# A change to a kernel

A Trainium2 kernel in Tile for eight cores. Each change is traced through the code before it is run; then its result is given, and at the end why.

## The inputs

From the reference program:

~~~python
D_MODEL = 1024
BATCH = 1
SEQ = 1024
DEPTH = 1
RET_HEADS = 4
RET_HEAD_DIM = 128
RET_WIDTH = RET_HEADS * RET_HEAD_DIM
RET_CHUNK = 128
ROPE_BASE = 10000.0
SGU_GROUPS = 4
SGU_GROUP_DIM = 128
SGU_WIDTH = SGU_GROUPS * SGU_GROUP_DIM
SGU_CHUNK = 128
MIX_WIDTH = RET_WIDTH + SGU_WIDTH
PROJ_WIDTH = 4 * RET_WIDTH + 2 * SGU_WIDTH
D_FF = 2816
CONV_WIDTH = 3
EPS = 1e-6
kernel_name = "hymba_style_retention_sgu_convffn"
_first_inputs = setup_float32
_narrow_inputs = setup_float32
~~~

The reference program's inputs, by name, type and shape, before any split over the cores:

~~~text
x: bfloat16 [1, 1024, 1024]
mix_norm_g: bfloat16 [1, 1024]
w_in: bfloat16 [1, 1024, 3072]
ret_norm_g: bfloat16 [1, 512]
sgu_ln_g: bfloat16 [1, 4, 128]
sgu_ln_b: bfloat16 [1, 4, 128]
sgu_w_s: bfloat16 [1, 4, 128, 128]
sgu_b_s: bfloat16 [1, 4, 128]
w_out: bfloat16 [1, 1024, 1024]
ffn_norm_g: bfloat16 [1, 1024]
w_up: bfloat16 [1, 1024, 5632]
conv_w: bfloat16 [1, 3, 5632]
conv_b: bfloat16 [1, 5632]
w_down: bfloat16 [1, 2816, 1024]
final_norm_g: bfloat16 [1024]
~~~

## The kernel

This version passes the check below.

~~~python
import numpy as np
import ml_dtypes
from concourse import bass, mybir
from concourse.libnrt import PhysicalAddress, get_dma_mask_from_physical, logical_to_physical_core_id
BF = mybir.dt.bfloat16
F32 = mybir.dt.float32
ACT = mybir.ActivationFunctionType
ALU = mybir.AluOpType
EPS = 1e-6
GROUPS = [list(range(8))]
POOL = [mybir.EngineType.Pool]
GRP = [(0, 3), (3, 3), (6, 3), (9, 2)]
SND = [(0, 4), (4, 4), (8, 2), (10, 1)]
def input_shard_spec():
    return {
        "x": (None, ("core_a", "core_b"), None),
        "ret_norm_g": (None, "hbm"),
        "sgu_ln_g": (None, "hbm", None),
        "sgu_ln_b": (None, "hbm", None),
        "sgu_w_s": (None, "hbm", None, None),
        "sgu_b_s": (None, "hbm", None),
    }
def _tables():
    C = 128
    lg = np.log(1.0 - np.power(2.0, -5.0 - np.arange(4)))
    pos = np.arange(C)
    diff = pos[:, None] - pos[None, :]
    dm = np.where(diff >= 0, np.exp(lg[:, None, None] * np.maximum(diff, 0)[None]), 0.0)
    sc = 128.0 ** -0.5
    maskT = np.transpose(dm, (2, 0, 1)) * sc
    kd = np.exp(lg[:, None] * (C - 1.0 - pos)[None]) * sc
    qd = np.exp(lg[:, None] * (pos + 1.0)[None])
    cd = np.exp(lg * C)
    inv = np.power(10000.0, -np.arange(64) / 64)
    ang = np.arange(1024)[:, None] * inv[None, :]
    cos, sin = np.cos(ang), np.sin(ang)
    tb = np.zeros((8, 128, 768))
    tf = np.zeros((8, 128, 152))
    for n in range(8):
        p, hf = n // 2, n % 2
        hs = [2 * hf, 2 * hf + 1]
        for s in range(2):
            chunk = 2 * p + (hf if s == 0 else 1 - hf)
            odd = chunk % 2
            rs = slice(chunk * 128, chunk * 128 + 128)
            o = s * 192
            tb[n, :, o:o + 64] = cos[rs]
            tb[n, :, o + 64:o + 128] = -sin[rs]
            tb[n, :, o + 128:o + 192] = sin[rs]
            tf[n, :, 148 + 2 * s] = odd
            tf[n, :, 149 + 2 * s] = 1.0 if (not odd and p > 0) else 0.0
            for i, h in enumerate(hs):
                tf[n, :, s * 2 + i] = kd[h] * (1.0 if odd else cd[h]) * cd[h] ** (-2.0 * p)
                tf[n, :, 4 + s * 2 + i] = 0.0 if odd else kd[h] * cd[h] ** (1.0 - 2.0 * p)
                tf[n, :, 8 + s * 2 + i] = qd[h] * cd[h] ** (2.0 * p - 2.0 + odd)
        tb[n, :, 384:640] = maskT[:, hs, :].reshape(128, 256)
        tb[n, :, 640:768] = np.triu(np.ones((128, 128)))
        for R in range(8):
            tf[n, :, 12 + R] = 1.0 if (R % 2 == hf and R // 2 < p) else 0.0
        tf[n, :, 20:148] = (np.arange(128)[:, None] % 64 == np.arange(128)[None, :] % 64)
    return tb.reshape(1024, 768), tf.reshape(1024, 152)
def _phys(arm, r):
    lg = arm.logical % 128
    return logical_to_physical_core_id(lg - lg % 8 + r, arm.node_id_4, trn_type="TRN2")
def _send(cc, arm, dst_rank, out_ap, in_ap, sem):
    dst = _phys(arm, dst_rank)
    mask = get_dma_mask_from_physical(arm.pa.phys, dst)
    pa = PhysicalAddress.from_phys(dst)
    cc.remote_dma(out_ap, in_ap, remote_sem=sem, pid=pa.pnc, routing_id=pa.rid, dma_engine_mask=mask)
def _nmask(arm, src_rank, dst_rank):
    return bin(get_dma_mask_from_physical(_phys(arm, src_rank), _phys(arm, dst_rank))).count("1")
def kernel(tc, ins, outs):
    nc = tc.nc
    x, out = ins["x"], outs[0]
    bf16 = ml_dtypes.bfloat16
    tb_np, tf_np = _tables()
    ident_d = nc.inline_tensor(np.eye(128).astype(bf16), name="c_ident")
    tb_d = nc.inline_tensor(tb_np.astype(bf16), name="c_tb")
    tf_d = nc.inline_tensor(tf_np.astype(np.float32), name="c_tf")
    w_in, w_out, w_up, w_down = ins["w_in"][0], ins["w_out"][0], ins["w_up"][0], ins["w_down"][0]
    ENG = mybir.EngineType
    with tc.sbuf_pool(name="sb", bufs=1) as sb, tc.psum_pool(name="ps", bufs=1) as ps, \
            nc.allow_low_precision(reason="bf16 intermediates"), nc.allow_non_contiguous_dma(reason="params"):
        def T(name, shape, dt=BF, **kw):
            return sb.tile(shape, dt, name=name, **kw)
        def PT(name, shape=(128, 512), dt=F32, tag="bank"):
            return ps.tile(list(shape), dt, name=name, tag=tag, bufs=6 if tag == "bank" else 2)
        tall = T("tall", [128, 8, 256])
        prc = T("prc", [128, 2, 512])
        HT = T("HT", [128, 2, 8, 130])
        hrc = T("hrc", [128, 16])
        ra = [T("ra%d" % g, [128, n, 128]) for g, (_, n) in enumerate(SND)]
        oall = [T("oall%d" % h, [128, 7, 512]) for h in range(2)]
        shared = [tall[:], prc[:], HT[:, 1], hrc[:]] + [t[:] for t in ra] + [oall[0][:], oall[1][:]]
        with tc.collective(replica_groups=GROUPS, shared_outs=shared, sems=11) as cc, \
                tc.manual_schedule(engines={ENG.PE, ENG.Pool}):
            sems = cc.sems
            ident = T("ident", [128, 128])
            mrow = T("mrow", [8, 128])
            nc.scalar.dma_start(out=mrow[:], in_=ins["mix_norm_g"][0].rearrange("(k p) -> k p", p=128))
            nc.scalar.dma_start(out=ident[:], in_=ident_d[:, :])
            pid = nc.sync.partition_id()
            hf = pid % 2
            xs = [T("xs%d" % s, [128, 1024]) for s in range(2)]
            nc.sync.dma_start(out=xs[1][:], in_=x[0, bass.ds((1 - hf) * 128, 128), :])
            nc.sync.dma_start(out=xs[0][:], in_=x[0, bass.ds(hf * 128, 128), :])
            w_in_v = w_in.rearrange("(k p) (s n) -> p k s n", p=128, n=512)
            SEC = [(1, 2), (0, 5), (3, 4)]
            win = [T("win%d" % i, [128, 8, 2, 256], tag="w8", bufs=6) for i in range(3)]
            for i in range(3):
                for kk in range(2):
                    ks = slice(kk * 4, kk * 4 + 4)
                    for q in range(2):
                        nc.sync.dma_start(out=win[i][:, ks, q, :], in_=w_in_v[:, ks, SEC[i][q], bass.ds(hf * 256, 256)])
            gpid = nc.gpsimd.partition_id()
            ghf = gpid % 2
            tf = T("tf", [128, 152], F32)
            tb = T("tb", [128, 768])
            nc.gpsimd.dma_start(out=tf[:], in_=tf_d[bass.ds(gpid * 128, 128), :])
            nc.gpsimd.dma_start(out=tb[:], in_=tb_d[bass.ds(gpid * 128, 128), :])
            wsr = T("wsr", [128, 2, 128])
            lng = T("lng", [128, 256])
            lnb = T("lnb", [128, 256])
            nc.gpsimd.dma_start(out=wsr[:], in_=ins["sgu_w_s"][0].rearrange("g t s -> t g s"))
            pairm = tf[:, 20:148]
            mhalf = T("mhalf", [128, 8], F32)
            nc.vector.memset(mhalf[:], -0.5)
            dmy = T("dmy", [128, 512])
            nc.vector.memset(dmy[:], 0.0)
            dact = T("dact", [128, 1])
            nc.scalar.activation(dact[:], dmy[:, 0:1], ACT.Gelu)
            prow = T("prow", [4, 128])
            crow = T("crow", [8, 1408])
            hS = T("hS", [128, 8, 130])
            nc.vector.memset(hS[:, :, 0:2], 0.0)
            nc.vector.memset(hrc[:], 0.0)
            for h in range(2):
                nc.vector.tensor_copy(oall[h][:], dmy[:].unsqueeze(1).to_broadcast([128, 7, 512]))
            def warm(n, name):
                w = PT(name, tag="acc")
                for i in range(n):
                    nc.tensor.matmul(w[:], dmy[:, 0:128], dmy[:], start=True, stop=True)
            def rsqrt(name, src, n, scale):
                t = T(name + "_v", [128, n], F32)
                d = T(name, [128, n], F32)
                nc.vector.tensor_scalar(t[:], src, scale, EPS, ALU.mult, ALU.add)
                nc.gpsimd.tensor_tensor(d[:], t[:], mhalf[:, 0:n], ALU.pow)
                return d
            HS = [slice(0, 128), slice(128, 256)]
            warm(8, "warm0")
            gp = PT("gp", [128, 8], BF)
            nc.tensor.transpose(gp[:], mrow[:], ident[0:8, 0:8])
            gm = T("gm", [128, 8], F32)
            nc.vector.tensor_copy(gm[:], gp[:])
            sq = T("sq", [128, 1024])
            xT, r, rh = [None, None], [None, None], [None, None]
            for s in (1, 0):
                ss = T("ss%d" % s, [128, 1], F32)
                nc.scalar.activation(sq[:], xs[s][:], ACT.Square, accum_out=ss[:])
                r[s] = rsqrt("r%d" % s, ss[:], 1, 1.0 / 1024)
                rh[s] = T("rh%d" % s, [128, 1], F32)
                nc.vector.tensor_scalar(rh[s][:], r[s][:], 0.5, None, ALU.mult)
                xT[s] = T("xT%d" % s, [128, 8, 128])
                for b in range(2):
                    t = PT("xtp%d%d" % (s, b), [128, 4, 128], BF)
                    for i in range(4):
                        nc.tensor.transpose(t[:, i, :], xs[s][:, (b * 4 + i) * 128:(b * 4 + i) * 128 + 128], ident[:])
                    nc.vector.tensor_tensor(xT[s][:, b * 4:b * 4 + 4, :], t[:], gm[:, b * 4:b * 4 + 4].unsqueeze(2).to_broadcast([128, 4, 128]), ALU.mult)
            wsT = T("wsT", [128, 2, 128])
            t = PT("wst_p", [128, 2, 128], BF)
            for g in range(2):
                nc.tensor.transpose(t[:, g, :], wsr[:, g, :], ident[:])
            nc.vector.tensor_tensor(wsT[:], t[:], tb[:, 640:768].unsqueeze(1).to_broadcast([128, 2, 128]), ALU.mult)
            nc.gpsimd.dma_start(out=lng[:], in_=ins["sgu_ln_g"][0].rearrange("g d -> (g d)").partition_broadcast(128))
            nc.gpsimd.dma_start(out=lnb[:], in_=ins["sgu_ln_b"][0].rearrange("g d -> (g d)").partition_broadcast(128))
            nc.gpsimd.dma_start(out=prow[0:2, :], in_=ins["ret_norm_g"][0].rearrange("(k p) -> k p", p=128))
            nc.gpsimd.dma_start(out=prow[2:4, :], in_=ins["sgu_b_s"][0])
            ffg = T("ffg", [128, 512])
            fng = T("fng", [128, 512])
            for c in range(2):
                nc.gpsimd.dma_start(out=ffg[c * 64:c * 64 + 64, :], in_=ins["ffn_norm_g"][0, c * 512:c * 512 + 512].partition_broadcast(64))
            cw_v = ins["conv_w"][0].rearrange("t (h c q) -> t h c q", h=2, q=1408)
            cb_v = ins["conv_b"].rearrange("o (h c q) -> (o h) c q", h=2, q=1408)
            for h in range(2):
                nc.gpsimd.dma_start(out=crow[h * 4:h * 4 + 3, :], in_=cw_v[:, h, bass.ds(ghf, 1), :].rearrange("t o q -> t (o q)"))
                nc.gpsimd.dma_start(out=crow[h * 4 + 3:h * 4 + 4, :], in_=cb_v[h:h + 1, bass.ds(ghf, 1), :].rearrange("h o q -> h (o q)"))
            idm = T("idm", [128, 8, 128])
            for R in range(8):
                nc.vector.tensor_scalar(idm[:, R, :], ident[:], tf[:, 12 + R:13 + R], None, ALU.mult)
            dq = T("dq", [128, 4, 128])
            for i in range(4):
                nc.vector.tensor_scalar(dq[:, i, :], ident[:], tf[:, 8 + i:9 + i], None, ALU.mult)
            pj = {}
            def proj(i, s, kk):
                if kk == 0:
                    pj[i, s] = PT("proj%d%d" % (i, s), tag="bank" if i < 2 else "acc")
                for k in range(kk * 4, kk * 4 + 4):
                    nc.tensor.matmul(pj[i, s][:], xT[s][:, k, :], win[i][:, k].rearrange("p a n -> p (a n)"), start=(k == 0), stop=(k == 7))
            def rotary(a, s, name):
                o = T(name, [128, 256])
                t1 = T(name + "1", [128, 2, 128])
                t2 = T(name + "2", [128, 2, 2, 64])
                av = a.rearrange("p (h t d) -> p h t d", h=2, t=2)
                cc_ = tb[:, s * 192:s * 192 + 64].unsqueeze(1).to_broadcast([128, 4, 64])
                nc.vector.tensor_tensor(t1[:].rearrange("p h (t d) -> p (h t) d", t=2), a.rearrange("p (h d) -> p h d", h=4), cc_, ALU.mult)
                for z in range(2):
                    sn = tb[:, s * 192 + 64 + 64 * z:s * 192 + 128 + 64 * z].unsqueeze(1).to_broadcast([128, 2, 64])
                    nc.vector.tensor_tensor(t2[:, :, z, :], av[:, :, 1 - z, :], sn, ALU.mult)
                nc.vector.tensor_tensor(o[:], t1[:].rearrange("p h d -> p (h d)"), t2[:].rearrange("p h t d -> p (h t d)"), ALU.add)
                return o
            kvs, krot, kt, kx = [None] * 2, [None] * 2, [None] * 2, [None] * 2
            for kk in range(2):
                for s in (1, 0):
                    proj(0, s, kk)
            for s in (1, 0):
                p = pj[0, s]
                kvs[s] = T("kvs%d" % s, [128, 512])
                nc.scalar.activation(kvs[s][:], p[:], ACT.Copy, scale=r[s][:])
                krot[s] = rotary(kvs[s][:, 0:256], s, "krot%d" % s)
                kt[s] = T("kt%d" % s, [128, 256])
                kx[s] = T("kx%d" % s, [128, 256])
                for h in range(2):
                    nc.vector.tensor_scalar(kt[s][:, HS[h]], krot[s][:, HS[h]], tf[:, s * 2 + h:s * 2 + h + 1], None, ALU.mult)
                for h in range(2):
                    nc.vector.tensor_scalar(kx[s][:, HS[h]], krot[s][:, HS[h]], tf[:, 4 + s * 2 + h:5 + s * 2 + h], None, ALU.mult)
            def val(s, h):
                return kvs[s][:, 256 + h * 128:384 + h * 128]
            qrot, vn3 = [None] * 2, [None] * 2
            def qsv(s):
                p = pj[1, s]
                qs = T("qs%d" % s, [128, 256])
                nc.scalar.activation(qs[:], p[:, 0:256], ACT.Copy, scale=r[s][:])
                gv = T("gv%d" % s, [128, 256], F32)
                nc.scalar.activation(gv[:], p[:, 256:512], ACT.Gelu, scale=r[s][:])
                qrot[s] = rotary(qs[:], s, "qrot%d" % s)
                st = T("st%d" % s, [128, 2, 6], F32)
                mv = T("mv%d" % s, [128, 2, 2], F32)
                for g in range(2):
                    nc.vector.bn_stats(st[:, g, :], gv[:, HS[g]])
                    nc.vector.bn_aggr(mv[:, g, :], st[:, g, :])
                vt = T("vt%d" % s, [128, 2], F32)
                nc.vector.tensor_scalar(vt[:], mv[:, :, 1], EPS, None, ALU.add)
                return gv, mv, vt
            def vnorm(s, gv, mv, vt):
                rstd = T("rstd%d" % s, [128, 2], F32)
                nc.gpsimd.tensor_tensor(rstd[:], vt[:], mhalf[:, 0:2], ALU.pow)
                vn = T("vn%d" % s, [128, 256])
                for g in range(2):
                    nc.vector.tensor_scalar(vn[:, HS[g]], gv[:, HS[g]], mv[:, g, 0:1], rstd[:, g:g + 1], ALU.subtract, ALU.mult)
                vn2 = T("vn2_%d" % s, [128, 256])
                nc.vector.tensor_tensor(vn2[:], vn[:], lng[:], ALU.mult)
                vn3[s] = T("vn3_%d" % s, [128, 256])
                nc.vector.tensor_tensor(vn3[s][:], vn2[:], lnb[:], ALU.add)
            for s in (1, 0):
                proj(1, s, 0)
            tp = PT("tp", [128, 256])
            for h in range(2):
                for s in (1, 0):
                    nc.tensor.matmul(tp[:, HS[h]], kt[s][:, HS[h]], val(s, h), start=(s == 1), stop=(s == 0))
            tsb = T("tsb", [128, 256])
            nc.scalar.copy(tsb[:], tp[:])
            mp = PT("mp", [128, 2, 256])
            for s in (1, 0):
                for h in range(2):
                    nc.tensor.matmul(mp[:, s, HS[h]], kx[s][:, HS[h]], val(s, h), start=True, stop=True)
            msb = T("msb", [128, 2, 256])
            nc.scalar.copy(msb[:], mp[:])
            n = cc.remote_dma_broadcast_einops(tall[:], tsb[:], remote_sem=sems[0], repeat="R p f -> S p R f")
            kv_trigger = cc.last_trigger
            for s in (1, 0):
                proj(1, s, 1)
            q1 = qsv(1)
            vnorm(1, *q1)
            q0 = qsv(0)
            vnorm(0, *q0)
            def after(d, other):
                tc.add_manual_dep(d.ins, other.ins.name, mybir.DependencyInfo(mybir.DependencyClass.Sync, mybir.DependencyReason.DATA), reason="keeps the DMA queues short")
            loads = []
            def load(o, i, gate=None):
                d = nc.sync.dma_start(out=o, in_=i)
                if gate is None:
                    gate = loads[-3] if len(loads) >= 3 else kv_trigger
                after(d, gate)
                loads.append(d)
            wout = T("wout", [128, 2, 2, 1024], tag="w8", bufs=6)
            w_out_v = w_out.rearrange("(a q) n -> a q n", a=2)
            for a in (1, 0):
                load(wout[:, a], w_out_v[a, bass.ds(hf * 256, 256), :].rearrange("(b p) n -> p b n", p=128))
            qT, qd, sc = [None] * 2, [None] * 2, [None] * 2
            def qk(s):
                t = PT("qkp%d" % s, [128, 4, 128], BF)
                for h in range(2):
                    nc.tensor.transpose(t[:, h, :], krot[s][:, HS[h]], ident[:])
                for h in range(2):
                    nc.tensor.transpose(t[:, 2 + h, :], qrot[s][:, HS[h]], ident[:])
                qT[s] = T("qkT%d" % s, [128, 4, 128])
                nc.vector.tensor_copy(qT[s][:], t[:])
                t2 = PT("qdp%d" % s, [128, 2, 128])
                for h in range(2):
                    nc.tensor.matmul(t2[:, h, :], qrot[s][:, HS[h]], dq[:, s * 2 + h, :], start=True, stop=True)
                qd[s] = T("qd%d" % s, [128, 2, 128])
                nc.scalar.copy(qd[s][:], t2[:])
            def scores():
                scp = PT("scp", [128, 2, 256])
                for s in (1, 0):
                    for h in range(2):
                        nc.tensor.matmul(scp[:, s, HS[h]], qT[s][:, h, :], qT[s][:, 2 + h, :], start=True, stop=True)
                for s in (1, 0):
                    sc[s] = T("sc%d" % s, [128, 256])
                    nc.vector.tensor_tensor(sc[s][:], scp[:, s], tb[:, 384:640], ALU.mult)
            sg, gu = [None] * 2, [None] * 2
            def gates(s):
                p = pj[2, s]
                th = T("th%d" % s, [128, 256])
                gh = T("gh%d" % s, [128, 256])
                sg[s] = T("sg%d" % s, [128, 256])
                gu[s] = T("gu%d" % s, [128, 256])
                nc.scalar.activation(gu[s][:], p[:, 256:512], ACT.Gelu, scale=r[s][:])
                nc.scalar.activation(th[:], p[:, 0:256], ACT.Tanh, scale=rh[s][:])
                nc.vector.tensor_scalar(gh[:], p[:, 0:256], rh[s][:], None, ALU.mult)
                nc.vector.scalar_tensor_tensor(sg[s][:], th[:], 1.0, gh[:], ALU.add, ALU.mult)
            for s in (1, 0):
                proj(2, s, 0)
            qk(1)
            qk(0)
            pp = PT("pp", [128, 4], BF)
            nc.tensor.transpose(pp[:], prow[:], ident[0:4, 0:4])
            par = T("par", [128, 4], F32)
            nc.vector.tensor_copy(par[:], pp[:])
            cc.wait_inc(sems[0], n, acquire=[tall[:]])
            Pp = PT("Pp", [128, 256])
            for R in range(8):
                nc.tensor.matmul(Pp[:], idm[:, R, :], tall[:, R, :], start=(R == 0), stop=(R == 7))
            scores()
            proj(2, 1, 1)
            gates(1)
            mixS = [T("mixS%d" % s, [128, 256]) for s in range(2)]
            mixT = [T("mixT%d" % s, [128, 4, 128]) for s in range(2)]
            rr, mg = [None] * 2, [None] * 2
            rp = PT("rp", [128, 2, 256])
            for s in (1, 0):
                st_sb = T("state%d" % s, [128, 256])
                nc.vector.tensor_tensor(st_sb[:], Pp[:], msb[:, 1 - s], ALU.add)
                for h in range(2):
                    nc.tensor.matmul(rp[:, s, HS[h]], sc[s][:, HS[h]], val(s, h), start=True, stop=False)
                    nc.tensor.matmul(rp[:, s, HS[h]], qd[s][:, h, :], st_sb[:, HS[h]], start=False, stop=True)
                rss = T("rss%d" % s, [128, 2], F32)
                for h in range(2):
                    nc.scalar.activation(sq[:, HS[h]], rp[:, s, HS[h]], ACT.Square, accum_out=rss[:, h:h + 1])
                rr[s] = rsqrt("rr%d" % s, rss[:], 2, 1.0 / 128)
            mxp = PT("mxp", [128, 2, 256])
            for s in (1, 0):
                for g in range(2):
                    nc.tensor.matmul(mxp[:, s, HS[g]], wsT[:, g, :], vn3[s][:, HS[g]], start=True, stop=True)
            def mixes(s):
                for g in range(2):
                    nc.vector.scalar_tensor_tensor(mixS[s][:, HS[g]], mxp[:, s, HS[g]], par[:, 2 + g:3 + g], gu[s][:, HS[g]], ALU.add, ALU.mult)
                mg[s] = T("mg%d" % s, [128, 256])
                nc.vector.tensor_tensor(mg[s][:], rp[:, s], sg[s][:], ALU.mult)
            mixes(1)
            proj(2, 0, 1)
            gates(0)
            mixes(0)
            nc.scalar.activation(dact[:], sg[0][:, 0:1], ACT.Silu)
            mst = PT("mst", [128, 2, 2, 128], BF)
            mrt = None
            def sguT(s):
                for b in range(2):
                    nc.tensor.transpose(mst[:, s, b, :], mixS[s][:, HS[b]], ident[:])
                nc.vector.tensor_copy(mixT[s][:, 2:4, :], mst[:, s])
            def retT(s):
                dg = T("dgr%d" % s, [128, 2, 128])
                for h in range(2):
                    nc.vector.tensor_scalar(dg[:, h, :], ident[:], rr[s][:, h:h + 1], None, ALU.mult)
                    nc.tensor.matmul(mrt[:, s, h, :], mg[s][:, HS[h]], dg[:, h, :], start=True, stop=True)
                nc.scalar.activation(mixT[s][:, 0, :], mrt[:, s, 0, :], ACT.Copy, scale=par[:, 0:1])
                nc.vector.tensor_scalar(mixT[s][:, 1, :], mrt[:, s, 1, :], par[:, 1:2], None, ALU.mult)
            wo = {}
            def wpart(s, h, b, start, stop):
                for c in range(2):
                    nc.tensor.matmul(wo[s, h][c * 64:c * 64 + 64, :], mixT[s][:, b, h * 64:h * 64 + 64],
                                     wout[:, b // 2, b % 2, c * 512:c * 512 + 512], start=start, stop=stop, skip_group_check=True)
            def addin(p, lhs, rhs, stop):
                for c in range(2):
                    nc.tensor.matmul(p[c * 64:c * 64 + 64, :], lhs(c), rhs(c), start=False, stop=stop, skip_group_check=True)
            sguT(1)
            for h in range(2):
                wo[1, h] = PT("wo1%d" % h)
            mrt = PT("mrt", [128, 2, 2, 128])
            for b in (2, 3):
                for h in range(2):
                    wpart(1, h, b, b == 2, False)
                if b == 2:
                    retT(1)
            for h in range(2):
                wo[0, h] = PT("wo0%d" % h, tag="acc")
            psb = T("psb", [128, 2, 512])
            for h in range(2):
                for b in (0, 1):
                    wpart(1, h, b, False, b == 1)
                if h == 0:
                    nc.vector.tensor_copy(psb[:, h], wo[1, h][:])
                else:
                    psb_done = nc.scalar.copy(psb[:, h], wo[1, h][:])
            sguT(0)
            retT(0)
            for b in (2, 3):
                for h in range(2):
                    wpart(0, h, b, b == 2, False)
            for arm in tc.SwitchCoreId(POOL, n=512):
                me = arm.logical % 8
                _send(cc, arm, me ^ 1, prc[:].rearrange("p h n -> p (h n)"), psb[:].rearrange("p h n -> p (h n)"), sems[1])
                cc.wait_inc(sems[1], _nmask(arm, me ^ 1, me), acquire=[prc[:]])
            for h in range(2):
                addin(wo[0, h], lambda c: ident[:, h * 64:h * 64 + 64], lambda c: xs[0][:, c * 512:c * 512 + 512], False)
            for h in range(2):
                for b in (0, 1):
                    wpart(0, h, b, False, False)
            x1 = [T("x1_%d" % h, [128, 512], F32) for h in range(2)]
            s2 = [T("s2_%d" % h, [128, 1], F32) for h in range(2)]
            x1b = [T("x1b%d" % h, [128, 512]) for h in range(2)]
            r2 = [None, None]
            hal = T("hal", [128, 8, 2])
            for h in range(2):
                addin(wo[0, h], lambda c: ident[:, c * 64:c * 64 + 64], lambda c: prc[:, h], True)
                nc.scalar.activation(sq[:, 0:512], wo[0, h][:], ACT.Square, accum_out=s2[h][:])
                nc.vector.tensor_tensor(x1b[h][:], wo[0, h][:], ffg[:], ALU.mult)
            for h in range(2):
                sp2 = PT("sp2_%d" % h, [128, 1])
                nc.tensor.matmul(sp2[:], pairm, s2[h][:], start=True, stop=True)
                r2[h] = rsqrt("r2_%d" % h, sp2[:], 1, 1.0 / 1024)
            for h in range(2):
                dg = T("dg%d" % h, [128, 128])
                nc.vector.tensor_scalar(dg[:], ident[:], r2[h][:], None, ALU.mult)
                hp = PT("hp%d" % h, [128, 4, 2, 64])
                for b in range(4):
                    nc.tensor.matmul(hp[:, b].rearrange("p c s -> p (c s)"), x1b[h][:, b * 128:b * 128 + 128], dg[:], start=True, stop=True)
                cs = slice(2 + h * 64, 66 + h * 64)
                hv = hp[:].rearrange("p b c s -> p c b s")
                hs_done = nc.scalar.copy(hS[:, :, cs].rearrange("p (c b) s -> p c b s", c=2), hv)
                nc.vector.tensor_copy(HT[:, 0, :, cs].rearrange("p (c b) s -> p c b s", c=2), hv)
            nc.vector.tensor_copy(hal[:], hS[:, :, 128:130])
            for h in range(2):
                nc.vector.tensor_copy(x1[h][:], wo[0, h][:])
            for arm in tc.SwitchCoreId(POOL, n=512):
                me = arm.logical % 8
                _send(cc, arm, me ^ 1, HT[:, 1].rearrange("p k f -> p (k f)"), hS[:].rearrange("p k f -> p (k f)"), sems[3])
                if me % 2 == 1 and me < 7:
                    for d in (me + 1, me + 2):
                        _send(cc, arm, d, hrc[:], hal[:].rearrange("p k f -> p (k f)"), sems[4])
                cc.wait_inc(sems[3], _nmask(arm, me ^ 1, me), acquire=[HT[:, 1]])
                if me >= 2:
                    cc.wait_inc(sems[4], _nmask(arm, me // 2 * 2 - 1, me), acquire=[hrc[:]])
            for c in range(2):
                nc.gpsimd.dma_start(out=fng[c * 64:c * 64 + 64, :], in_=ins["final_norm_g"][c * 512:c * 512 + 512].partition_broadcast(64))
            for s in range(2):
                hl = T("hl%d" % s, [128, 8, 2])
                nc.vector.tensor_scalar(hl[:], hrc[:].rearrange("p (k f) -> p k f", f=2), tf[:, 149 + 2 * s:150 + 2 * s], None, ALU.mult)
                nc.vector.scalar_tensor_tensor(HT[:, s, :, 0:2], HT[:, 1 - s, :, 128:130], tf[:, 148 + 2 * s:149 + 2 * s], hl[:], ALU.mult, ALU.add)
            cp = PT("cp", [128, 11, 8], BF)
            for c in range(11):
                nc.tensor.transpose(cp[:, c, :], crow[:, c * 128:c * 128 + 128], ident[0:8, 0:8])
            conv = T("conv", [128, 11, 8], F32)
            nc.vector.tensor_copy(conv[:], cp[:])
            wup = [T("wup%d" % g, [128, 2, 8, n * 128]) for g, (_, n) in enumerate(GRP)]
            w_up_v = w_up.rearrange("(k p) n -> p k n", p=128)
            for g, (c0, n_) in enumerate(GRP):
                for ab in range(2):
                    for kk in range(2):
                        gate = {(1, 1, 0): psb_done, (2, 1, 0): hs_done}.get((g, ab, kk))
                        load(wup[g][:, ab, kk * 4:kk * 4 + 4], w_up_v[:, kk * 4:kk * 4 + 4, bass.ds(hf * 1408 + ab * 2816 + c0 * 128, n_ * 128)], gate)
            wdn = [[T("wdn%d%d" % (z, i), [128, 4, 1024], tag="w8", bufs=6) for i in range(3)] for z in range(2)]
            w_dn_v = w_down.rearrange("(z c q) n -> z q c n", z=2, q=128)
            for z in range(2):
                row = hf if z == 0 else 1 - hf
                for c0 in range(0, 11, 2):
                    n_ = min(2, 11 - c0)
                    load(wdn[z][c0 // 4][:, c0 % 4:c0 % 4 + n_], w_dn_v[bass.ds(row, 1), :, c0:c0 + n_].rearrange("z q c n -> q (z c) n"))
            acts = [T("act%d" % g, [128, 2, n_, 128]) for g, (_, n_) in enumerate(SND)]
            where = {}
            for g, (c0, n_) in enumerate(SND):
                for i in range(n_):
                    where[c0 + i] = (g, i)
            for c in range(11):
                g, i = [(g, c - c0) for g, (c0, n_) in enumerate(GRP) if c0 <= c < c0 + n_][0]
                ys = []
                for ab in range(2):
                    p = PT("up%d_%d" % (c, ab), [128, 2, 130])
                    for k in range(8):
                        nc.tensor.matmul(p[:], wup[g][:, ab, k, i * 128:i * 128 + 128], HT[:, :, k, :], start=(k == 0), stop=(k == 7))
                    cw = lambda t: conv[:, c, ab * 4 + t:ab * 4 + t + 1]
                    y = T("y%d_%d" % (c, ab), [128, 2, 128], F32, tag="y", bufs=3)
                    nc.scalar.activation(y[:], p[:, :, 2:130], ACT.Identity, scale=cw(2), bias=cw(3))
                    y1 = T("z%d_%d" % (c, ab), [128, 2, 128], F32, tag="z", bufs=2)
                    nc.vector.scalar_tensor_tensor(y1[:], p[:, :, 1:129], cw(1), y[:], ALU.mult, ALU.add)
                    y2 = T("v%d_%d" % (c, ab), [128, 2, 128], BF, tag="v", bufs=4)
                    nc.vector.scalar_tensor_tensor(y2[:], p[:, :, 0:128], cw(0), y1[:], ALU.mult, ALU.add)
                    ys.append(y2)
                sa = T("sa%d" % c, [128, 2, 128], tag="sa", bufs=3)
                nc.scalar.activation(sa[:], ys[0][:], ACT.Silu)
                g, i = where[c]
                nc.vector.tensor_tensor(acts[g][:, :, i, :], sa[:], ys[1][:], ALU.mult)
                if i == SND[g][1] - 1:
                    for arm in tc.SwitchCoreId(POOL, n=512):
                        me = arm.logical % 8
                        _send(cc, arm, me ^ 1, ra[g][:].rearrange("p c f -> p (c f)"), acts[g][:, 1].rearrange("p c f -> p (c f)"), sems[5 + g])
                        cc.wait_inc(sems[5 + g], _nmask(arm, me ^ 1, me), acquire=[ra[g][:]])
            dp = [PT("dp%d" % h, tag="acc") for h in range(2)]
            cnt = [0, 0]
            def down(h, z, c):
                g, i = where[c]
                a = acts[g][:, 0, i, :] if z == 0 else ra[g][:, i, :]
                for cc_ in range(2):
                    nc.tensor.matmul(dp[h][cc_ * 64:cc_ * 64 + 64, :], a[:, h * 64:h * 64 + 64], wdn[z][c // 4][:, c % 4, cc_ * 512:cc_ * 512 + 512],
                                     start=(cnt[h] == 0), stop=(cnt[h] == 21))
                cnt[h] += 1
            def final(h):
                x2 = T("x2_%d" % h, [128, 512], F32)
                nc.vector.tensor_tensor(x2[:], dp[h][:], x1[h][:], ALU.add)
                s3 = T("s3_%d" % h, [128, 1], F32)
                nc.scalar.activation(sq[:, 0:512], x2[:], ACT.Square, accum_out=s3[:])
                sp3 = PT("sp3_%d" % h, [128, 1])
                nc.tensor.matmul(sp3[:], pairm, s3[:], start=True, stop=True)
                r3 = rsqrt("r3_%d" % h, sp3[:], 1, 1.0 / 1024)
                of = T("of%d" % h, [128, 512])
                nc.vector.scalar_tensor_tensor(of[:], x2[:], r3[:], fng[:], ALU.mult, ALU.mult)
                for arm in tc.SwitchCoreId(POOL, n=512):
                    me = arm.logical % 8
                    if me:
                        _send(cc, arm, 0, oall[h][:, me - 1, :], of[:], sems[9 + h])
                    else:
                        cc.wait_inc(sems[9 + h], sum(_nmask(arm, rk, 0) for rk in range(1, 8)), acquire=[oall[h][:]])
                ov = out[0].rearrange("(r z s) (c n) -> z c s r n", z=2, s=64, c=2)
                for c in range(2):
                    nc.scalar.dma_start(out=ov[h, c, :, 0, :], in_=of[c * 64:c * 64 + 64, :])
                    nc.sync.dma_start(out=ov[h, c, :, 1:8, :], in_=oall[h][c * 64:c * 64 + 64])
            for c in range(10):
                down(0, 0, c)
            for c in range(8):
                down(0, 1, c)
            down(0, 0, 10)
            for c in range(4):
                down(1, 0, c)
            for c in (8, 9, 10):
                down(0, 1, c)
            for c in range(4, 8):
                down(1, 0, c)
            sp3_hook = final(0)
            for c in range(8, 11):
                down(1, 0, c)
            for c in range(11):
                down(1, 1, c)
            final(1)
~~~

## The check

Each version is built for the chip and then run in the instruction-level simulator with its race detector on. The run must end, and the outputs must be finite and agree with the reference within bounds. A version can fail by a data race, a semaphore race, a deadlock, NaN or inf, wrong values, a read of memory that it has not written, or a refusal by the build. The simulator fills memory that was never written with NaN and refuses most reads of bytes that still belong to an earlier tile. Tile gives a tile its slot at its first write; tiles of one tag take their slots in the order in which the code first writes them, while other ready work may be reordered; a deadlock over slots is found when the kernel is built.

## Change 1, to the kernel above

~~~diff
--- before.py
+++ after.py
@@ -91,9 +91,12 @@
         hrc = T("hrc", [128, 16])
         ra = [T("ra%d" % g, [128, n, 128]) for g, (_, n) in enumerate(SND)]
         oall = [T("oall%d" % h, [128, 7, 512]) for h in range(2)]
+        nc.gpsimd.memset(hrc[:], 0.0)
+        for h in range(2):
+            nc.gpsimd.memset(oall[h][:].bitcast(F32), 0.0)
         shared = [tall[:], prc[:], HT[:, 1], hrc[:]] + [t[:] for t in ra] + [oall[0][:], oall[1][:]]
         with tc.collective(replica_groups=GROUPS, shared_outs=shared, sems=11) as cc, \
-                tc.manual_schedule(engines={ENG.PE, ENG.Pool}):
+                tc.manual_schedule(engines={ENG.PE, ENG.Pool, ENG.DVE, ENG.Activation}):
             sems = cc.sems
             ident = T("ident", [128, 128])
             mrow = T("mrow", [8, 128])
@@ -133,9 +136,6 @@
             crow = T("crow", [8, 1408])
             hS = T("hS", [128, 8, 130])
             nc.vector.memset(hS[:, :, 0:2], 0.0)
-            nc.vector.memset(hrc[:], 0.0)
-            for h in range(2):
-                nc.vector.tensor_copy(oall[h][:], dmy[:].unsqueeze(1).to_broadcast([128, 7, 512]))
             def warm(n, name):
                 w = PT(name, tag="acc")
                 for i in range(n):
@@ -153,19 +153,21 @@
             gm = T("gm", [128, 8], F32)
             nc.vector.tensor_copy(gm[:], gp[:])
             sq = T("sq", [128, 1024])
-            xT, r, rh = [None, None], [None, None], [None, None]
-            for s in (1, 0):
-                ss = T("ss%d" % s, [128, 1], F32)
-                nc.scalar.activation(sq[:], xs[s][:], ACT.Square, accum_out=ss[:])
-                r[s] = rsqrt("r%d" % s, ss[:], 1, 1.0 / 1024)
-                rh[s] = T("rh%d" % s, [128, 1], F32)
-                nc.vector.tensor_scalar(rh[s][:], r[s][:], 0.5, None, ALU.mult)
+            xT, r, rh, ss = [None, None], [None, None], [None, None], [None, None]
+            for s in (1, 0):
+                ss[s] = T("ss%d" % s, [128, 1], F32)
+                nc.scalar.activation(sq[:], xs[s][:], ACT.Square, accum_out=ss[s][:])
                 xT[s] = T("xT%d" % s, [128, 8, 128])
                 for b in range(2):
                     t = PT("xtp%d%d" % (s, b), [128, 4, 128], BF)
                     for i in range(4):
                         nc.tensor.transpose(t[:, i, :], xs[s][:, (b * 4 + i) * 128:(b * 4 + i) * 128 + 128], ident[:])
                     nc.vector.tensor_tensor(xT[s][:, b * 4:b * 4 + 4, :], t[:], gm[:, b * 4:b * 4 + 4].unsqueeze(2).to_broadcast([128, 4, 128]), ALU.mult)
+            for s in (1, 0):
+                r[s] = rsqrt("r%d" % s, ss[s][:], 1, 1.0 / 1024)
+            for s in (1, 0):
+                rh[s] = T("rh%d" % s, [128, 1], F32)
+                nc.vector.tensor_scalar(rh[s][:], r[s][:], 0.5, None, ALU.mult)
             wsT = T("wsT", [128, 2, 128])
             t = PT("wst_p", [128, 2, 128], BF)
             for g in range(2):
@@ -175,15 +177,6 @@
             nc.gpsimd.dma_start(out=lnb[:], in_=ins["sgu_ln_b"][0].rearrange("g d -> (g d)").partition_broadcast(128))
             nc.gpsimd.dma_start(out=prow[0:2, :], in_=ins["ret_norm_g"][0].rearrange("(k p) -> k p", p=128))
             nc.gpsimd.dma_start(out=prow[2:4, :], in_=ins["sgu_b_s"][0])
-            ffg = T("ffg", [128, 512])
-            fng = T("fng", [128, 512])
-            for c in range(2):
-                nc.gpsimd.dma_start(out=ffg[c * 64:c * 64 + 64, :], in_=ins["ffn_norm_g"][0, c * 512:c * 512 + 512].partition_broadcast(64))
-            cw_v = ins["conv_w"][0].rearrange("t (h c q) -> t h c q", h=2, q=1408)
-            cb_v = ins["conv_b"].rearrange("o (h c q) -> (o h) c q", h=2, q=1408)
-            for h in range(2):
-                nc.gpsimd.dma_start(out=crow[h * 4:h * 4 + 3, :], in_=cw_v[:, h, bass.ds(ghf, 1), :].rearrange("t o q -> t (o q)"))
-                nc.gpsimd.dma_start(out=crow[h * 4 + 3:h * 4 + 4, :], in_=cb_v[h:h + 1, bass.ds(ghf, 1), :].rearrange("h o q -> h (o q)"))
             idm = T("idm", [128, 8, 128])
             for R in range(8):
                 nc.vector.tensor_scalar(idm[:, R, :], ident[:], tf[:, 12 + R:13 + R], None, ALU.mult)
@@ -218,9 +211,10 @@
                 nc.scalar.activation(kvs[s][:], p[:], ACT.Copy, scale=r[s][:])
                 krot[s] = rotary(kvs[s][:, 0:256], s, "krot%d" % s)
                 kt[s] = T("kt%d" % s, [128, 256])
+                for h in range(2):
+                    nc.vector.tensor_scalar(kt[s][:, HS[h]], krot[s][:, HS[h]], tf[:, s * 2 + h:s * 2 + h + 1], None, ALU.mult)
+            for s in (1, 0):
                 kx[s] = T("kx%d" % s, [128, 256])
-                for h in range(2):
-                    nc.vector.tensor_scalar(kt[s][:, HS[h]], krot[s][:, HS[h]], tf[:, s * 2 + h:s * 2 + h + 1], None, ALU.mult)
                 for h in range(2):
                     nc.vector.tensor_scalar(kx[s][:, HS[h]], krot[s][:, HS[h]], tf[:, 4 + s * 2 + h:5 + s * 2 + h], None, ALU.mult)
             def val(s, h):
@@ -242,11 +236,9 @@
                 nc.vector.tensor_scalar(vt[:], mv[:, :, 1], EPS, None, ALU.add)
                 return gv, mv, vt
             def vnorm(s, gv, mv, vt):
-                rstd = T("rstd%d" % s, [128, 2], F32)
-                nc.gpsimd.tensor_tensor(rstd[:], vt[:], mhalf[:, 0:2], ALU.pow)
                 vn = T("vn%d" % s, [128, 256])
                 for g in range(2):
-                    nc.vector.tensor_scalar(vn[:, HS[g]], gv[:, HS[g]], mv[:, g, 0:1], rstd[:, g:g + 1], ALU.subtract, ALU.mult)
+                    nc.vector.tensor_scalar(vn[:, HS[g]], gv[:, HS[g]], mv[:, g, 0:1], rstd[s][:, g:g + 1], ALU.subtract, ALU.mult)
                 vn2 = T("vn2_%d" % s, [128, 256])
                 nc.vector.tensor_tensor(vn2[:], vn[:], lng[:], ALU.mult)
                 vn3[s] = T("vn3_%d" % s, [128, 256])
@@ -269,10 +261,21 @@
             kv_trigger = cc.last_trigger
             for s in (1, 0):
                 proj(1, s, 1)
-            q1 = qsv(1)
-            vnorm(1, *q1)
-            q0 = qsv(0)
-            vnorm(0, *q0)
+            qv = [None, qsv(1)]
+            qv[0] = qsv(0)
+            rstd = [None, None]
+            for s in (1, 0):
+                rstd[s] = T("rstd%d" % s, [128, 2], F32)
+                nc.gpsimd.tensor_tensor(rstd[s][:], qv[s][2][:], mhalf[:, 0:2], ALU.pow)
+            ffg = T("ffg", [128, 512])
+            fng = T("fng", [128, 512])
+            for c in range(2):
+                nc.gpsimd.dma_start(out=ffg[c * 64:c * 64 + 64, :], in_=ins["ffn_norm_g"][0, c * 512:c * 512 + 512].partition_broadcast(64))
+            cw_v = ins["conv_w"][0].rearrange("t (h c q) -> t h c q", h=2, q=1408)
+            cb_v = ins["conv_b"].rearrange("o (h c q) -> (o h) c q", h=2, q=1408)
+            for h in range(2):
+                nc.gpsimd.dma_start(out=crow[h * 4:h * 4 + 3, :], in_=cw_v[:, h, bass.ds(ghf, 1), :].rearrange("t o q -> t (o q)"))
+                nc.gpsimd.dma_start(out=crow[h * 4 + 3:h * 4 + 4, :], in_=cb_v[h:h + 1, bass.ds(ghf, 1), :].rearrange("h o q -> h (o q)"))
             def after(d, other):
                 tc.add_manual_dep(d.ins, other.ins.name, mybir.DependencyInfo(mybir.DependencyClass.Sync, mybir.DependencyReason.DATA), reason="keeps the DMA queues short")
             loads = []
@@ -323,6 +326,8 @@
                 proj(2, s, 0)
             qk(1)
             qk(0)
+            vnorm(1, *qv[1])
+            vnorm(0, *qv[0])
             pp = PT("pp", [128, 4], BF)
             nc.tensor.transpose(pp[:], prow[:], ident[0:4, 0:4])
             par = T("par", [128, 4], F32)
@@ -333,10 +338,9 @@
                 nc.tensor.matmul(Pp[:], idm[:, R, :], tall[:, R, :], start=(R == 0), stop=(R == 7))
             scores()
             proj(2, 1, 1)
-            gates(1)
             mixS = [T("mixS%d" % s, [128, 256]) for s in range(2)]
             mixT = [T("mixT%d" % s, [128, 4, 128]) for s in range(2)]
-            rr, mg = [None] * 2, [None] * 2
+            rr, mg, rss, dgr = [None] * 2, [None] * 2, [None] * 2, [None] * 2
             rp = PT("rp", [128, 2, 256])
             for s in (1, 0):
                 st_sb = T("state%d" % s, [128, 256])
@@ -344,24 +348,31 @@
                 for h in range(2):
                     nc.tensor.matmul(rp[:, s, HS[h]], sc[s][:, HS[h]], val(s, h), start=True, stop=False)
                     nc.tensor.matmul(rp[:, s, HS[h]], qd[s][:, h, :], st_sb[:, HS[h]], start=False, stop=True)
-                rss = T("rss%d" % s, [128, 2], F32)
-                for h in range(2):
-                    nc.scalar.activation(sq[:, HS[h]], rp[:, s, HS[h]], ACT.Square, accum_out=rss[:, h:h + 1])
-                rr[s] = rsqrt("rr%d" % s, rss[:], 2, 1.0 / 128)
             mxp = PT("mxp", [128, 2, 256])
             for s in (1, 0):
                 for g in range(2):
                     nc.tensor.matmul(mxp[:, s, HS[g]], wsT[:, g, :], vn3[s][:, HS[g]], start=True, stop=True)
+            gates(1)
+            for s in (1, 0):
+                rss[s] = T("rss%d" % s, [128, 2], F32)
+                for h in range(2):
+                    nc.scalar.activation(sq[:, HS[h]], rp[:, s, HS[h]], ACT.Square, accum_out=rss[s][:, h:h + 1])
             def mixes(s):
                 for g in range(2):
                     nc.vector.scalar_tensor_tensor(mixS[s][:, HS[g]], mxp[:, s, HS[g]], par[:, 2 + g:3 + g], gu[s][:, HS[g]], ALU.add, ALU.mult)
+            def mgs(s):
                 mg[s] = T("mg%d" % s, [128, 256])
                 nc.vector.tensor_tensor(mg[s][:], rp[:, s], sg[s][:], ALU.mult)
+            def diag(s):
+                dgr[s] = T("dgr%d" % s, [128, 2, 128])
+                for h in range(2):
+                    nc.vector.tensor_scalar(dgr[s][:, h, :], ident[:], rr[s][:, h:h + 1], None, ALU.mult)
             mixes(1)
+            for s in (1, 0):
+                rr[s] = rsqrt("rr%d" % s, rss[s][:], 2, 1.0 / 128)
+            mgs(1)
             proj(2, 0, 1)
-            gates(0)
-            mixes(0)
-            nc.scalar.activation(dact[:], sg[0][:, 0:1], ACT.Silu)
+            diag(1)
             mst = PT("mst", [128, 2, 2, 128], BF)
             mrt = None
             def sguT(s):
@@ -369,10 +380,8 @@
                     nc.tensor.transpose(mst[:, s, b, :], mixS[s][:, HS[b]], ident[:])
                 nc.vector.tensor_copy(mixT[s][:, 2:4, :], mst[:, s])
             def retT(s):
-                dg = T("dgr%d" % s, [128, 2, 128])
-                for h in range(2):
-                    nc.vector.tensor_scalar(dg[:, h, :], ident[:], rr[s][:, h:h + 1], None, ALU.mult)
-                    nc.tensor.matmul(mrt[:, s, h, :], mg[s][:, HS[h]], dg[:, h, :], start=True, stop=True)
+                for h in range(2):
+                    nc.tensor.matmul(mrt[:, s, h, :], mg[s][:, HS[h]], dgr[s][:, h, :], start=True, stop=True)
                 nc.scalar.activation(mixT[s][:, 0, :], mrt[:, s, 0, :], ACT.Copy, scale=par[:, 0:1])
                 nc.vector.tensor_scalar(mixT[s][:, 1, :], mrt[:, s, 1, :], par[:, 1:2], None, ALU.mult)
             wo = {}
@@ -387,23 +396,26 @@
             for h in range(2):
                 wo[1, h] = PT("wo1%d" % h)
             mrt = PT("mrt", [128, 2, 2, 128])
+            retT(1)
             for b in (2, 3):
                 for h in range(2):
                     wpart(1, h, b, b == 2, False)
-                if b == 2:
-                    retT(1)
+            gates(0)
+            mixes(0)
+            diag(0)
+            mgs(0)
+            nc.scalar.activation(dact[:], sg[0][:, 0:1], ACT.Silu)
+            psb = T("psb", [128, 2, 512])
+            for b in (0, 1):
+                wpart(1, 0, b, False, b == 1)
+            nc.vector.tensor_copy(psb[:, 0], wo[1, 0][:])
+            sguT(0)
+            for b in (0, 1):
+                wpart(1, 1, b, False, b == 1)
+            psb_done = nc.scalar.copy(psb[:, 1], wo[1, 1][:])
+            retT(0)
             for h in range(2):
                 wo[0, h] = PT("wo0%d" % h, tag="acc")
-            psb = T("psb", [128, 2, 512])
-            for h in range(2):
-                for b in (0, 1):
-                    wpart(1, h, b, False, b == 1)
-                if h == 0:
-                    nc.vector.tensor_copy(psb[:, h], wo[1, h][:])
-                else:
-                    psb_done = nc.scalar.copy(psb[:, h], wo[1, h][:])
-            sguT(0)
-            retT(0)
             for b in (2, 3):
                 for h in range(2):
                     wpart(0, h, b, b == 2, False)
@@ -425,23 +437,33 @@
                 addin(wo[0, h], lambda c: ident[:, c * 64:c * 64 + 64], lambda c: prc[:, h], True)
                 nc.scalar.activation(sq[:, 0:512], wo[0, h][:], ACT.Square, accum_out=s2[h][:])
                 nc.vector.tensor_tensor(x1b[h][:], wo[0, h][:], ffg[:], ALU.mult)
+            dg = [T("dg%d" % h, [128, 128]) for h in range(2)]
             for h in range(2):
                 sp2 = PT("sp2_%d" % h, [128, 1])
                 nc.tensor.matmul(sp2[:], pairm, s2[h][:], start=True, stop=True)
                 r2[h] = rsqrt("r2_%d" % h, sp2[:], 1, 1.0 / 1024)
-            for h in range(2):
-                dg = T("dg%d" % h, [128, 128])
-                nc.vector.tensor_scalar(dg[:], ident[:], r2[h][:], None, ALU.mult)
+            hps = []
+            for h in range(2):
+                nc.vector.tensor_scalar(dg[h][:], ident[:], r2[h][:], None, ALU.mult)
                 hp = PT("hp%d" % h, [128, 4, 2, 64])
+                hps.append(hp)
                 for b in range(4):
-                    nc.tensor.matmul(hp[:, b].rearrange("p c s -> p (c s)"), x1b[h][:, b * 128:b * 128 + 128], dg[:], start=True, stop=True)
+                    nc.tensor.matmul(hp[:, b].rearrange("p c s -> p (c s)"), x1b[h][:, b * 128:b * 128 + 128], dg[h][:], start=True, stop=True)
+            for h in range(2):
                 cs = slice(2 + h * 64, 66 + h * 64)
-                hv = hp[:].rearrange("p b c s -> p c b s")
+                hv = hps[h][:].rearrange("p b c s -> p c b s")
                 hs_done = nc.scalar.copy(hS[:, :, cs].rearrange("p (c b) s -> p c b s", c=2), hv)
-                nc.vector.tensor_copy(HT[:, 0, :, cs].rearrange("p (c b) s -> p c b s", c=2), hv)
-            nc.vector.tensor_copy(hal[:], hS[:, :, 128:130])
+            nc.vector.tensor_copy(hal[:].rearrange("p (c b) s -> p c b s", c=2), hps[1][:, :, :, 62:64].rearrange("p b c s -> p c b s"))
+            for h in range(2):
+                cs = slice(2 + h * 64, 66 + h * 64)
+                nc.vector.tensor_copy(HT[:, 0, :, cs].rearrange("p (c b) s -> p c b s", c=2), hps[h][:].rearrange("p b c s -> p c b s"))
             for h in range(2):
                 nc.vector.tensor_copy(x1[h][:], wo[0, h][:])
+            cp = PT("cp", [128, 11, 8], BF)
+            for c in range(11):
+                nc.tensor.transpose(cp[:, c, :], crow[:, c * 128:c * 128 + 128], ident[0:8, 0:8])
+            conv = T("conv", [128, 11, 8], F32)
+            nc.vector.tensor_copy(conv[:], cp[:])
             for arm in tc.SwitchCoreId(POOL, n=512):
                 me = arm.logical % 8
                 _send(cc, arm, me ^ 1, HT[:, 1].rearrange("p k f -> p (k f)"), hS[:].rearrange("p k f -> p (k f)"), sems[3])
@@ -457,11 +479,6 @@
                 hl = T("hl%d" % s, [128, 8, 2])
                 nc.vector.tensor_scalar(hl[:], hrc[:].rearrange("p (k f) -> p k f", f=2), tf[:, 149 + 2 * s:150 + 2 * s], None, ALU.mult)
                 nc.vector.scalar_tensor_tensor(HT[:, s, :, 0:2], HT[:, 1 - s, :, 128:130], tf[:, 148 + 2 * s:149 + 2 * s], hl[:], ALU.mult, ALU.add)
-            cp = PT("cp", [128, 11, 8], BF)
-            for c in range(11):
-                nc.tensor.transpose(cp[:, c, :], crow[:, c * 128:c * 128 + 128], ident[0:8, 0:8])
-            conv = T("conv", [128, 11, 8], F32)
-            nc.vector.tensor_copy(conv[:], cp[:])
             wup = [T("wup%d" % g, [128, 2, 8, n * 128]) for g, (_, n) in enumerate(GRP)]
             w_up_v = w_up.rearrange("(k p) n -> p k n", p=128)
             for g, (c0, n_) in enumerate(GRP):
~~~

### Trace

1. Hunks in diff order:
 - `hrc` and `oall` are zeroed by Pool memsets before the collective opens. `manual_schedule` gains DVE and Activation.
 - The old DVE zeroing of `hrc` and `oall` goes.
 - `ss` becomes a list, and the two `rsqrt` and `rh` passes follow both `xT` passes.
 - The DMAs of `ffg` and `crow` move behind the `rstd` pows.
 - `kx` gets its own loop after `kt`.
 - `rstd` leaves `vnorm`; both `qsv` run first, and `vnorm` moves after `qk(0)`.
 - `gates(1)`, the squares, `rr`, `mixes`, `mgs` and `diag` are reordered (banks `rp`, `mxp`, tag "acc").
 - `retT(1)` precedes the first `wpart`; `gates(0)` follows it; the `psb` copies are unrolled; `wo[0,h]` comes last.
 - `dg` and `hps` become lists; `hal` reads PSUM; `cp`/`conv` move ahead of the halo exchange.

2. Zeroing. `oall[h]` is [128, 7, 512] bf16, 7168 bytes per partition; `.bitcast(F32)` gives [128, 7, 256], the same bytes, 4-byte elements. The target is SBUF, and the Trainium skill lists `memset` among the GpSimd operations. `hrc` is [128, 16]. Could a peer's write land before the zeroing? The memset now stands before the collective is entered, earlier than in the old code. Cores 0 and 1 never receive `hrc`, and cores 1 to 7 never receive `oall`, so the zeros must survive there; no later local line writes either tile. The entry code of the collective is not printed. `dmy`, still memset by DVE, keeps its other readers `warm` and `dact`.

3. Manual order on four engines. With PE, Pool, DVE and ACT each kept in code order, two faults to look for are a consumer written before its producer and a slot, in PSUM or SBUF, whose release stands after the first write that needs it. The remaining steps check both. SP only loads, with gates `psb_done` and `hs_done`, which are ACT instructions; no ACT work before those two copies reads `wup` or `wdn`.

4. Front part. `ss[s]` is written by ACT Square before either `rsqrt`. `sq` is overwritten by the second Square on the same engine and never read. DVE does four `xT` products, which need `gm` and the transposes, then `tensor_scalar` for r1, r0, then `rh`. Pool does pow r1, pow r0. `kvs[s]` reads `r[s]` later. `gates` reads `rh[s]` later. This closes.

5. `kt`/`kx`. `krot[1]` and `krot[0]` are both set in the first loop; the second loop reads them with columns `4 + s*2 + h`. `tp` needs `kt`, `mp` needs `kx`; both follow. No index changed.

6. `rstd`. `qv = [None, qsv(1)]`, then `qv[0] = qsv(0)`; `qv[s][2]` is `vt`. `vnorm(1, *qv[1])` passes gv, mv, vt; `rstd[s]` inside is now the outer list, bound before the call. Does Pool block? Its order is broadcast, pow, pow, `ffg` and `crow` DMAs, `wait_inc(sems[0])`. The pows need DVE `vt`, which needs `gv` by ACT, which needs proj 11 and 10, whose second halves precede on PE. None needs the gather. Closed. `lng` and `lnb` are still loaded earlier, and `vn3` is ready in code order before `mxp`.

7. Moved DMAs. `ffg` is first read at `x1b`; `crow` first at `cp`. `cw_v`, `cb_v` and `ghf` are defined by then. `fng` is loaded after the halo arm, as before. No reader runs ahead.

8. Slots of tag "bank" (6). First writes in order: gp, xtp×4, wst_p, proj01, proj00, proj11, proj10, tp, mp, qkp1, qdp1, qkp0, qdp0, pp, Pp, scp, rp, mxp, mst, mrt, wo10, wo11.
 - At mp: proj11, proj10, tp, mp are live, 4.
 - At scp: Pp, scp, and earlier ones with their readers already listed.
 - At mxp: Pp has been read by `state1` and `state0`, scp by `sc`; rp and mxp remain.
 - At `sguT(1)`: rp, mxp, mst. At `retT(1)`: mrt makes 4. `wpart(1,h,2)`: wo10, wo11 make 6, exactly the limit.
 
 Does a seventh come before a release? The next first write of the tag is sp2_0. By then `mixes(0)` has released mxp, `mgs(0)` rp, `psb` wo10 and wo11, `sguT(0)` mst and `retT(0)` mrt. No wait on a slot points forward.

9. Tag "acc" (2): warm0, proj21, proj20, wo00, wo01, dp0, dp1. `gates(1)` releases proj21 and `gates(0)` proj20. The new text first writes wo0 after both, since `gates(0)` stands before the unrolled `psb` block. wo0 is last read at `x1`, well before `dp`.

10. Producers in the middle part. `rr[1]` and `rr[0]` are set after both `rss`. `diag(1)` needs `rr[1]`, `mgs(1)` needs `sg[1]` from `gates(1)`. `retT(1)` needs `dgr[1]`, `mg[1]`; its mixT blocks 0 and 1 feed `wpart(1, h, 0..1)` later. `gates(0)` needs `proj(2,0,1)`, which stands before `diag(1)`. `retT(0)` needs `dgr[0]`, `mg[0]`, both written above it. `wpart(0,h,0..1)` comes after `retT(0)`. Every producer precedes its consumer.

11. Could regrouped PSUM traffic break an accumulation or collide? `mrt` has four self-contained start/stop matmuls at disjoint columns. `wo[1,h]` opens at b=2 with start on partitions 0-63 and 64-127, separate quadrants, and continues with b=3, 0, 1; other matmuls meanwhile go to other banks. The Trainium skill's PSUM page says `first_mm` clears only the bits of its own bank and quadrants, so the open sums hold. ACT Square and DVE `mgs` share rp's bank, and DVE's copy of `mst[:, 1]` shares a bank with the s=0 transposes; that page makes overlapping engine accesses there an error, and Tile orders same-bank pairs of engines within a tensor.

12. `hal`. Before, it copied `hS[:, :, 128:130]`. For h=1, `cs` is 66 to 130, so columns 128 and 129 are s = 62 and 63. The new source `hps[1][:, :, :, 62:64]` as p c b s, into `(c b)` with k = 4c + b, is the mapping of `hS`. Both narrow the same fp32 value to bf16. Source is PSUM, destination SBUF, engine DVE: legal. ACT and DVE both read hp1, and Tile serializes that pair.

13. Banks here: sp2_0, sp2_1, hp0, hp1, cp; at most five even if none were released. hp0 and hp1 end at the `HT` copies, before `cp`. `cp` is [128, 11, 8] bf16, 176 bytes, in one bank. `conv` is ready earlier than before. `hS[:, :, 0:2]` is still memset, so the full `hS` send reads written bytes; `HT[:, s, :, 0:2]` is fixed after the wait as before.

14. Up loop under ACT and DVE code order. For c=0: ACT y, DVE z, DVE v, twice, then sa, then acts. y (3), z (2), v (4) and sa (3) are each read before reuse: the fourth y belongs to c=1, ab=1, while the first was consumed in c=0. c=5 and c=10 behave alike. Sends at c=3, 7, 9, 10 wait only on the peer's equal send, issued before its own wait. `final(0)` on ACT and DVE needs only dp0; PE's sp3 matmul stands after it in code.

15. SBUF: the lists keep names already allocated with one buffer each; no tile is added and none grows.

16. Weighing: no fault was found. The riskiest accesses are the tight six-bank stretch at wo11, closed by the release of all six before sp2_0, and the zeroing placed before the collective, closed by there being no later local writer. What remains is the unprinted entry of the collective. The forecast is a pass.

Verdict before the run: it passes the check (chance of passing: 86 in 100).

### Result

The version passed the check.

## Why change 1 passed

A near version failed with a data race:

~~~text
concourse.bass_interp.WorkerRaceCondition: Worker process crashed during simulation: 1 (exit code 1)
Worker 1 raised bass_rust.RaceCondition: Multi-core race on oall0_108: prior op issued by core 0, current op issued by core 7 (detected on core 0)
WRITE(oall0_108) without proper synchronization with prior op WRITE(oall0_108) which is core 0 Pool instruction #15, but this WRITE is only synchronized with core 0 Pool instructions through #10.
Prior Instruction I-226 :  PL Memset wait:S[DMAHOSTGEN0_88]>=16 out=[dt.float32@oall0_108_set:[[1792, 128], [1, 1792]]] mode=Const constant=0  layer=timed_kernel
[cut]
~~~

From that version to this one:

~~~diff
--- before.py
+++ after.py
@@ -92,4 +92,7 @@
         ra = [T("ra%d" % g, [128, n, 128]) for g, (_, n) in enumerate(SND)]
         oall = [T("oall%d" % h, [128, 7, 512]) for h in range(2)]
+        nc.gpsimd.memset(hrc[:], 0.0)
+        for h in range(2):
+            nc.gpsimd.memset(oall[h][:].bitcast(F32), 0.0)
         shared = [tall[:], prc[:], HT[:, 1], hrc[:]] + [t[:] for t in ra] + [oall[0][:], oall[1][:]]
         with tc.collective(replica_groups=GROUPS, shared_outs=shared, sems=11) as cc, \
@@ -134,5 +137,4 @@
             hS = T("hS", [128, 8, 130])
             nc.vector.memset(hS[:, :, 0:2], 0.0)
-            nc.vector.memset(hrc[:], 0.0)
             def warm(n, name):
                 w = PT(name, tag="acc")
@@ -176,6 +178,4 @@
             nc.gpsimd.dma_start(out=prow[0:2, :], in_=ins["ret_norm_g"][0].rearrange("(k p) -> k p", p=128))
             nc.gpsimd.dma_start(out=prow[2:4, :], in_=ins["sgu_b_s"][0])
-            for h in range(2):
-                nc.gpsimd.memset(oall[h][:].bitcast(F32), 0.0)
             idm = T("idm", [128, 8, 128])
             for R in range(8):
~~~

The riskiest edit is the zeroing of `oall` on Pool. Cores 1 to 7 write `oall` on core 0 remotely, so core 0's memset must be ordered before those writes.

The near version put the memsets after the `prow` DMAs. Its message names core 0's Pool memset of `oall0_108`, instruction #15, and says core 7's write is "only synchronized with core 0 Pool instructions through #10". The rule comes from the message: a remote write must be ordered after the local write.

The chain from code: core 7's `of` depends on `Pp`, which reads `tall` after `sems[0]`. `tall` includes core 0's `tsb`, and `tsb` follows `kt`, `kvs` and `r[s]`, which are Pool `ALU.pow` results. Counting back from #15 over four DMAs (`lng`, `lnb`, two `prow`), #10 is likely the pow of `r[0]`. The broadcast reads `tsb`, so nothing on core 7's path waits for a memset behind that pow.

Now the memsets stand before the collective and ahead of both pows on Pool, so the chain, and likely the collective's entry (not printed), covers them. The Trainium skill says each Q7 core takes instructions in turn and completion needs all eight.

In the starting kernel DVE zeroed `oall` ahead of `kt`, likely covered by the same chain.

On a chip. No chip run of this version is shown, and a pass in the simulator leaves that open.

The trace in hindsight. Step 2 asked the deciding question, then left it to the unprinted collective entry. Step 16 called it "closed by there being no later local writer"; that protects the zeros but does not order a peer's write after the memset. The real order is the chain through the pows and `sems[0]`, or the entry. The outcome was right, this reason was not.

Step 6 lists `wait_inc(sems[0])` in Pool's order; it executes nothing and holds no engine by default. Step 14's "wait only on the peer's equal send" is false: each send depends on its own `acts`, and readers of `ra` wait for the count. Its "needs only dp0" is too narrow, since `final` also reads `x1` and `fng`, both written by then, and `sp3`, which PE writes inside `final`. Step 3's "SP only loads" is false too: `final` stores `oall` through `nc.sync`. That is harmless, because every load is written before those stores.

The slot counts hold: six banks at `wo11`, released before `sp2_0`. The pass settles the zeroing order in the simulator.

To carry over. When zeroing of a buffer that peers write remotely moves to another engine, follow the peer's write back to a completed compute instruction of that engine on this core (not a DMA or a send), and check that the zeroing stands at or before that instruction on its queue.
